# A change to a kernel

A Trainium2 kernel in raw Bass. Each change is traced through the code before it is run; then its result is given, and at the end why.

## The inputs

From the reference program:

~~~python
D_MODEL = 1024
BATCH = 1
SEQ = 256
DEPTH = 1
D_MIX = D_MODEL
D_CONV = D_MIX // 2
CONV_GROUPS = 8
CONV_GROUP_DIM = D_CONV // CONV_GROUPS
CONV_WIDTH = 3
GDN_HEADS = 4
GDN_HEAD_DIM = (D_MIX - D_CONV) // GDN_HEADS
GDN_WIDTH = GDN_HEADS * GDN_HEAD_DIM
GDN_CONV_WIDTH = 4
GDN_CHUNK = 64
D_FF = 2816
NORM_EPS = 1e-6
D_IN_PROJ = 3 * D_CONV + 4 * GDN_WIDTH + 2 * GDN_HEADS
CONV_DIM = 1024
CONV_KERNEL = 31
N_HEADS = 8
QK_NOPE_DIM = 128
QK_ROPE_DIM = 64
V_HEAD_DIM = 128
Q_LORA_RANK = 384
KV_LORA_RANK = 256
ROPE_THETA = 10000.0
Q_BLOCK = 128
D_FF_2 = 4 * D_MODEL
N_BRANCHES = 2
EPS = 1e-6
IN_WIDTHS = (2 * CONV_DIM, Q_LORA_RANK, KV_LORA_RANK, QK_ROPE_DIM, N_BRANCHES * D_MODEL)
IN_DIM = sum(IN_WIDTHS)
IN_SPLIT = tuple(int(v) for v in np.cumsum(IN_WIDTHS)[:-1])
_drawn_inputs = setup_inputs
def setup_inputs(seed=0):
    out = dict(first_inputs(seed))
    for name, value in second_inputs(seed + 1).items():
        if name != "x":
            out[name + "_2"] = value
    return out
def setup_inputs(seed=0):
    import zlib
    import numpy as np
    out = dict(_drawn_inputs(seed))
    spreads = {}
    factors = {'gdn_A_log': 3.783,
     'gdn_dt_bias': 8.0,
     'gdn_out_norm': 3.848,
     'ffn2_norm': 3.378,
     'b_ada_2': 3.886,
     'g_pre_mix_2': 7.503,
     'g_post_mix_2': 8.0,
     'g_pre_mlp_2': 8.0,
     'g_post_mlp_2': 8.0,
     'conv_b_2': 52.902,
     'conv_norm_g_2': 7.974,
     'conv_norm_b_2': 64.0,
     'q_norm_g_2': 8.0,
     'kv_norm_g_2': 8.0}
    for name, (base, spread) in spreads.items():
        noise = np.random.default_rng([zlib.crc32(name.encode()), seed]).standard_normal(out[name].shape)
        drawn = base * np.exp(spread * noise) if base else spread * noise
        out[name] = __import__('jax').numpy.asarray(drawn.astype(out[name].dtype))
    for name, factor in factors.items():
        out[name] = (out[name] * factor).astype(out[name].dtype)
    return out
~~~

## The kernel

This version passes the check below. Parts that the changes do not touch are left out, as marked.

~~~python
# ... lines 1 to 4 stand in the diff
F32 = mybir.dt.float32
F32R = mybir.dt.float32r
BF16 = mybir.dt.bfloat16
I32 = mybir.dt.int32
ACT = mybir.ActivationFunctionType
ALU = mybir.AluOpType
AX_X = mybir.AxisListType.X
P = 128
T = 256
D = 1024
KT = D // P
EPS = 1e-6
# ... lines 17 to 21 left out
CH = 128
# ... lines 23 to 25 left out
TAPS = 31
PAD = TAPS - 1
NH = 8
NOPE = 128
ROPE = 64
# ... lines 31 to 38 left out
ATT_SCALE = float((NOPE + ROPE) ** -0.5)
SLOTS = 3
SLAB = 2048
ADA_TILES = 6 * KT
# ... lines 43 to 46 left out
C = {}
# ... lines 48 to 50 left out
    C[_name] = _at
    _at += _width
N_CONST = _at
# ... lines 54 to 65 left out
STAGE_ROWS = tuple(_rows)
# ... lines 67 to 138 left out
SEQUENCES = {
    "x_high": (("n1_xh", 8), ("n2_xh", 8), ("mo_xh", 4), ("n3_xh", 8), ("h_xh", 8), ("c_xh", 8), ("h2_xh", 8)),
    "x_low": (("n1_xl", 8), ("n2_xl", 8), ("mo_xl", 4), ("n3_xl", 8), ("h_xl", 8), ("c_xl", 8), ("h2_xl", 8)),
    "y_high": (("lat_yh", 5), ("o_yh", 8), ("w_yh", 4)),
    "y_low": (("lat_yl", 5), ("o_yl", 8), ("w_yl", 4)),
# ... lines 144 to 146 left out
    "ffn_banks": (("ffn1_bank", 3), ("ffn2_bank", 3)),
    "sums": (("n1_stat", 1), ("n2_stat", 1), ("qk_stat", 1), ("short_stat", 1), ("o_stat", 1), ("n3_stat", 1),
             ("g_stat", 1), ("f_stat", 1), ("lat_stat", 1), ("ln_stat", 1), ("y_stat", 1), ("x3_stat", 1), ("z_stat", 1)),
# ... lines 150 to 157 stand in the diff
    "hidden": (("ffn1_h", FF_STEPS), ("ffn2_h", FF_STEPS), ("mlp_sq", MLP_STEPS)),
    "hidden_high": (("ffn1_fh", FF_STEPS), ("ffn2_fh", FF_STEPS), ("mlp_fh", MLP_STEPS)),
    "hidden_low": (("ffn1_fl", FF_STEPS), ("ffn2_fl", FF_STEPS), ("mlp_fl", MLP_STEPS)),
# ... lines 161 to 167 left out
PLAN = slab_plan()
SLAB_OF = {entry: s for s, entry in enumerate(PLAN)}
FIRST = {}
for _s, (_phase, _step) in enumerate(PLAN):
    FIRST.setdefault(_phase, _s)
N_SLABS = len(PLAN)
MIX_COL = [1536, 1792, 2048, 2304, 2560, 2816, -1, 512, 768, 1024, 1280, 0, 256, 3072, 3328]
QUERY_BANKS = ((0, 1), (3, 6), (4, 5))
KEY_BANKS, VALUE_BANKS = (7, 0, 1, 3), (6, 7, 0, 1)
# ... lines 177 to 182 stand in the diff
    phase, step = PLAN[s]
    if phase == "mix" and step == MIX_AB:
        return 2
    if phase == "lat" and step == 2:
# ... lines 187 to 200 left out
    def sync(self):
        self.engine.wait_ge(self.semaphore, self.n)
def slab_floats(s):
    phase, step = PLAN[s]
# ... lines 205 to 209 left out
def two_blocks(nc, a):
    with ExitStack() as ctx:
# ... lines 212 to 215 left out
        con = sb("con", [P, N_CONST])
# ... lines 217 to 219 left out
        resid = sb("resid", [P, KT, T])
        xh = sb("xh", [P, KT, T], F32R)
        xl = sb("xl", [P, KT, T], F32R)
# ... lines 223 to 225 left out
        ada = sb("ada", [P, ADA_TILES])
        mods = sb("mods", [P, 4, KT])
        c_act = sb("c_act", [P, KT])
        rstd = sb("rstd", [P, T])
        std = sb("std", [P, T])
# ... lines 231 to 237 left out
        att_col = sb("att_col", [P, 16])
        with ExitStack() as first:
            work1 = sb("work1", [P, 17600], where=first)
        yh = sb("yh", [P, KT, T], F32R)
        yl = sb("yl", [P, KT, T], F32R)
        work2 = sb("work2", [P, 13552])
        def tiles(ap, n):
            return ap.rearrange("p (n t) -> p n t", n=n)
        pt_mem = ada_raw[:, :, :].rearrange("p k m -> p (k m)")
        tap_mem = tiles(pt_mem[:, 6 * P:6 * P + 2 * T], 2)
        ps = [ctx.enter_context(nc.psum_tensor(f"ps{i}", [P, 512], F32)) for i in range(8)]
        def const(name, width, rows=P):
            return con[0:rows, C[name]:C[name] + width]
        ident, ones = const("ident", P), const("ones", P)
        eps, eps_sq = const("eps", 1), const("eps_sq", 1)
# ... lines 253 to 260 left out
        def pair(ap):
            return ap.rearrange("p (m t) -> p m t", m=2)
        def spread(ap, n):
            return ap.unsqueeze(1).to_broadcast([ap.shape[0], n, ap.shape[1]])
# ... lines 265 to 303 left out
        conv = tiles(w2(2048), KT)
        w_qn = w2(2048)
        qn = tiles(w_qn, KT)
# ... lines 307 to 313 left out
        kr_raw = w2(T)
        kr = w2(T)
        cosines = w2(T)
        sines = w2(T)
        stage = tiles(lt_mat[:, 0:5 * P], 5)
        lat = tiles(w_v[:, 0:5 * T], 5)
        lat_sq = tiles(w_qr[:, 0:5 * T], 5)
        v_sq = tiles(w_v, KT)
        ln_squares = tiles(w_qr, KT)
        f_squares = tiles(w_qr, KT)
# ... lines 324 to 329 stand in the diff
        prob_t = [pt_mem[:, n * 3 * P:(n + 1) * 3 * P] for n in range(2)]
        gate_mem = {"gate_b": tiles(con[:, N_CONST_BOTH:N_CONST_BOTH + KT * T], KT), "gate_a": qn}
        assert used["w1"] <= 17600 and used["w2"] <= 13552, used
# ... lines 333 to 337 left out
        def S(name):
            name = SHARED.get(name, (name, 0))[0]
            if name not in named:
                named[name] = sem("s_" + name)
            return named[name]
        def at(name, count):
            return S(name), count + SHARED.get(name, (name, 0))[1]
# ... lines 345 to 358 left out
        def _(sp):
# ... lines 360 to 365 left out
            def wide(s, slot_of, w, c0):
                free(s)
                sp.dma_start(slot(slot_of, KT), rows[w][:, :, bass.ds(c0, 256)]).then_inc(slot_loaded[slot_of % SLOTS], 16)
            def deep(s, slot_of, w, step):
                free(s)
                sp.dma_start(slot(slot_of, 2), rows[w][:, bass.ds(step * 2, 2), :]).then_inc(slot_loaded[slot_of % SLOTS], 16)
            def modulation(step):
                if not isinstance(step, int) or step:
                    sp.wait_ge(*at("ada_free", step))
                sp.dma_start(ada_raw[:, :, :], rows["w_ada_2"][:, :, bass.ds(step * 256, 256)]).then_inc(S("ada_loaded"), 16)
# ... lines 376 to 432 left out
            for n, c0 in enumerate(MIX_COL):
                s = FIRST["mix"] + n
                if n == MIX_AB:
                    free(s)
                    dst = raw[:, s % SLOTS, 0:KT * P].rearrange("p (k m) -> p k m", k=KT)
# ... lines 438 to 449 left out
            for s in range(FIRST["glu"], FIRST["mlp_in"]):
# ... lines 451 to 463 left out
                elif phase == "uq":
                    free(s)
                    for k in range(3):
# ... lines 467 to 469 left out
                        else:
                            dst, src = dst.rearrange("p (h c) -> p h c", h=NH), uq[:, k, :, NOPE:NOPE + ROPE]
                        sp.dma_start(dst, src).then_inc(slot_loaded[s % SLOTS], 16)
                else:
                    free(s)
                    for k in range(2):
                        dst = slot(s, 2)[:, k, :].rearrange("p (h c) -> p h c", h=NH)
# ... lines 477 to 496 left out
        def _(pool):
# ... lines 498 to 528 left out
            pool.dma_start(con[:, N_CONST_FIRST:], a["table"][:, N_CONST_FIRST:]).then_inc(S("con_rest"), 16)
# ... lines 530 to 535 left out
            for k in range(3):
                for t in range(4):
                    dst = cc if k == 0 else g_row
                    ins = pool.tensor_scalar(dst[:, t, :], mpad[:, t, k:k + T], col("conv_short_w", 4 * k + t), 0.0, ALU.mult,
# ... lines 540 to 548 left out
            pool.wait_ge(*at("mix_resid", 4))
# ... lines 550 to 555 left out
            def step(ins):
                ps_(ins)
                ps_.sync()
# ... lines 559 to 564 left out
            for dst, quarter, shift in ((sines, 0.0, 0.0), (cosines, 0.25, float(np.float32(np.pi / 2)))):
# ... lines 566 to 574 left out
                ins = pool.tensor_scalar(dst, dst, -lim, 0.0, ALU.max, ALU.add)
                if quarter:
                    ins.then_inc(S("angles"), 1)
# ... lines 578 to 581 left out
            for group in POOL_TILES:
                pool.wait_ge(*at("glu", group[-1] // 2 + 1))
                sums = conv[:, group[0]:group[-1] + 1, :]
                for k in range(TAPS):
                    for n, t in enumerate(group):
                        if k == 0:
                            ins = pool.tensor_scalar(conv[:, t, :], upad[:, t, 0:T], tap(0, t), col("conv_b_2", t), ALU.mult,
                                                     ALU.add)
                        else:
                            ins = pool.tensor_scalar(tap_mem[:, n, :], upad[:, t, k:k + T], tap(k, t), 0.0, ALU.mult, ALU.add)
                    ps_(ins)
                    ps_.sync()
                    if k:
                        ins = pool.tensor_tensor(sums, sums, tap_mem[:, 0:len(group), :], ALU.add)
                        if k < TAPS - 1:
                            ps_(ins)
# ... lines 598 to 612 stand in the diff
            def cast(s):
                act.wait_ge(slot_loaded[s % SLOTS], landed(s))
                if s >= SLOTS:
                    act.wait_ge(taken, s - SLOTS + 1)
                n = slab_floats(s)
                act.activation(wh[:, s % SLOTS, 0:n], raw[:, s % SLOTS, 0:n], ACT.Copy).then_inc(high_done, 1)
            def cast_in_loop(s, i, per, count):
                act.wait_ge(slot_loaded[s % SLOTS], i * (16 * count) + landed(s))
                act.wait_ge(taken, i * per + (s - SLOTS + 1))
                act.activation(wh[:, s % SLOTS, :], raw[:, s % SLOTS, :], ACT.Copy).then_inc(high_done, 1)
            def norm_in(n, ready, gain):
                for t in range(KT):
                    if t % 2 == 0:
                        act.wait_ge(*at(ready, t // 2 + 1))
                    act.activation(xh[:, t, :], resid[:, t, :], ACT.Copy, scale=col(gain, t)).then_inc(S(n + "_xh"), 1)
            def high_pair(n, ready, gain, b, high):
                act.wait_ge(*at(ready, b + 1))
                for t in (2 * b, 2 * b + 1):
                    act.activation(high[:, t, :], resid[:, t, :], ACT.Copy, scale=col(gain, t)).then_inc(S(n + "_xh"), 1)
            def square_pair(n, b):
                act.activation(sq[:, 2 * b:2 * b + 2, :], resid[:, 2 * b:2 * b + 2, :], ACT.Square).then_inc(S(n + "_sq"), 1)
            def root(n, src, dst, width):
                act.wait_ge(*at(n + "_stat", 1))
                act.activation(dst, src, ACT.Sqrt, scale=1.0 / width, bias=eps[0:dst.shape[0], :]).then_inc(S(n + "_std"), 1)
            def ffn(name):
                s0 = FIRST[name + "_gate"]
                def silu(count):
                    act.wait_ge(*at(name + "_gate", count))
                    act.activation(hid[:, 1, :], hid[:, 0, :], ACT.Silu).then_inc(S(name + "_silu"), 1)
                def round_hidden(count):
                    act.wait_ge(*at(name + "_h", count))
                    act.activation(fh[:, :, :], pair(hid[:, 3, :]), ACT.Copy).then_inc(S(name + "_fh"), 1)
# ... lines 645 to 656 left out
                if name == "ffn2":
                    act.wait_ge(*at("final_sq", 1))
                    act.activation(final_coef, final_sq, ACT.Sqrt, bias=eps).then_inc(S("final_coef"), 1)
                    act.wait_ge(*at("final_coef", 1))
            act.dma_start(con[:, 0:N_CONST_FIRST], a["table"][:, 0:N_CONST_FIRST]).then_inc(S("con"), 16)
# ... lines 662 to 665 left out
            for b in range(4):
                act.wait_ge(S(f"first_part{b}") if b < 3 else slot_loaded[0], 16)
                some = slice(512 * b, 512 * b + 512)
                act.activation(wh[:, 0, some], raw[:, 0, some], ACT.Copy).then_inc(S("high_part") if b < 3 else high_done, 1)
# ... lines 670 to 672 left out
                for t in (2 * b, 2 * b + 1):
                    act.activation(xh[:, t, :], turned_input(t), ACT.Copy, scale=col("ffn1_norm", t)).then_inc(S("n1_xh"), 1)
# ... lines 675 to 678 left out
            for b in (2, 3):
                act.wait_ge(*at("x_in", b + 1))
                act.activation(sq[:, 2 * b:2 * b + 2, :], resid[:, 2 * b:2 * b + 2, :], ACT.Square).then_inc(S("n1_sq_last"), 1)
# ... lines 682 to 729 left out
            for u in range(UNITS):
                act.activation(v_beta[:, u * P:(u + 1) * P], ps[2 + u // 4][:, (u % 4) * P:(u % 4 + 1) * P], ACT.Copy,
                               scale=cols[:, 8 + u:9 + u]).then_inc(S("v_nat"), 1)
# ... lines 733 to 736 left out
            for u in range(UNITS):
                dst = k_dec[:, u * P:(u + 1) * P] if u < 4 else k_be[:, (u - 4) * P:(u - 3) * P]
# ... lines 739 to 804 left out
            for n in range(3):
                cast(s + n + 3)
                act.wait_ge(taken, s + n + 1)
                bank = ps[4 + n % 2]
# ... lines 809 to 830 left out
            for n in range(3):
# ... lines 832 to 834 left out
                dst = qn[:, 4 * n:4 * n + 4, :] if n < 2 else qr_raw[:, :, :]
                for b in range(2):
                    act.activation(dst[:, 2 * b:2 * b + 2, :], pair(ps[QUERY_BANKS[n][b]][:, :]), ACT.Copy).then_inc(S("q"), 1)
# ... lines 838 to 840 left out
            for b, bank in enumerate(KEY_BANKS):
                act.activation(kn[:, 2 * b:2 * b + 2, :], pair(ps[bank][:, :]), ACT.Copy).then_inc(S("k"), 1)
# ... lines 843 to 845 left out
            for b, bank in enumerate(VALUE_BANKS):
                act.activation(v[:, b // 2, (b % 2) * 512:(b % 2 + 1) * 512], ps[bank][:, :], ACT.Copy).then_inc(S("v"), 1)
            def attn_exp(h):
# ... lines 849 to 851 left out
                for qt in range(2):
                    w = (qt + 1) * P
                    o = qt * P
                    act.activation(prob[h % 2][:, o:o + w], score[h % 2][:, o:o + w], ACT.Exp,
                                   scale=ATT_SCALE, bias=att_col[:, 8 * (h % 2) + 2 + qt:8 * (h % 2) + 3 + qt],
                                   accum_out=att_col[:, 8 * (h % 2) + 4 + qt:8 * (h % 2) + 5 + qt]).then_inc(S("att_exp"), 1)
# ... lines 858 to 863 left out
            def attn_probs(h):
                act.wait_ge(*at("att_turned", h + 1))
                act.activation(prob_t[h % 2], ps[(6, 3)[h % 2]][:, 0:3 * P], ACT.Copy).then_inc(S("att_pt"), 1)
            def attn_out(h):
# ... lines 868 to 870 left out
                act.activation(yh[:, h, :], head_out(h), ACT.Copy).then_inc(S("o_yh"), 1)
# ... lines 872 to 884 left out
            for b in range(4):
                act.wait_ge(*at("ln_cen", b + 1))
                act.activation(ln_squares[:, 2 * b:2 * b + 2, :], conv[:, 2 * b:2 * b + 2, :], ACT.Square).then_inc(S("ln_sq"), 1)
# ... lines 888 to 894 left out
            act.activation(std[:, :], std[:, :], ACT.Sqrt, scale=1.0 / D, bias=eps).then_inc(S("f_std"), 1)
            cast(s + 4)
            for t in range(KT):
                act.wait_ge(*at("ln_n", t // 2 + 1))
                act.activation(conv[:, t, :], conv[:, t, :], ACT.Silu, scale=col("conv_norm_g_2", t),
                               bias=col("conv_norm_b_2", t)).then_inc(S("ln_silu"), 1)
                act.wait_ge(*at("ln_silu", t + 1))
                act.activation(xh[:, t, :], conv[:, t, :], ACT.Copy).then_inc(S("c_xh"), 1)
                if t == 3:
                    cast(s + 5)
            cast(s + 6)
            for n in range(4):
                cast(FIRST["conv_out"] + n + 3)
                act.wait_ge(*at("mixed", n + 1))
                act.activation(yh[:, 2 * n:2 * n + 2, :], kn[:, 2 * n:2 * n + 2, :], ACT.Copy).then_inc(S("w_yh"), 1)
# ... lines 910 to 929 stand in the diff
                act.activation(fh[:, :, :], pair(hid[:, 0, :]), ACT.Square).then_inc(S("mlp_fh"), 1)
            cast(s0 + 3)
            square(1)
            with act.Fori(0, (MLP_STEPS - 1) // SLOTS - 1) as i:
# ... lines 934 to 939 left out
            for k in range(MLP_STEPS - SLOTS, MLP_STEPS):
                s = s0 + 2 * k - 1
                if s + 3 < N_SLABS:
                    cast(s + 3)
                act.wait_ge(taken, s + 2)
                square(k + 1)
                if s + 4 < N_SLABS:
                    cast(s + 4)
# ... lines 948 to 958 stand in the diff
            def sub(s):
                n = slab_floats(s)
                dve.wait_ge(high_done, s + 1)
                dve.tensor_tensor(wl[:, s % SLOTS, 0:n], raw[:, s % SLOTS, 0:n], wh[:, s % SLOTS, 0:n].bitcast(F32),
                                  ALU.subtract).then_inc(low_done, 1)
            def sub_in_loop(s, i, per):
                dve.wait_ge(high_done, i * per + (s + 1))
                dve.tensor_tensor(wl[:, s % SLOTS, :], raw[:, s % SLOTS, :], wh[:, s % SLOTS, :].bitcast(F32),
                                  ALU.subtract).then_inc(low_done, 1)
            def low_tiles(n, gain, tiles_of, high, low):
                for t in tiles_of:
                    dve.wait_ge(*at(n + "_xh", t + 1))
                    dve.scalar_tensor_tensor(low[:, t, :], resid[:, t, :], col(gain, t), high[:, t, :].bitcast(F32),
                                             ALU.mult, ALU.subtract).then_inc(S(n + "_xl"), 1)
            def inverse(n, dst, src):
                dve.wait_ge(*at(n + "_std", 1))
                dve.reciprocal(dst, src).then_inc(S(n + "_rstd"), 1)
                dve.wait_ge(*at(n + "_rstd", 1))
# ... lines 977 to 994 left out
            def ffn(name, n):
                s0 = FIRST[name + "_gate"]
                gate_bank, up_bank = FF_BANKS[name]
                def gate(s, count):
                    dve.wait_ge(taken, s + 1)
                    scaled(pair(hid[:, 0, :]), ps[gate_bank]).then_inc(S(name + "_gate"), 1)
                def up(s, count):
                    dve.wait_ge(taken, s + 1)
                    scaled(pair(hid[:, 2, :]), ps[up_bank]).then_inc(S(name + "_up"), 1)
                def hidden(count):
                    dve.wait_ge(*at(name + "_silu", count))
                    dve.wait_ge(*at(name + "_up", count))
                    dve.tensor_tensor(hid[:, 3, :], hid[:, 1, :], hid[:, 2, :], ALU.mult).then_inc(S(name + "_h"), 1)
                def rest(count):
                    dve.wait_ge(*at(name + "_fh", count))
                    dve.tensor_tensor(fl[:, :, :], pair(hid[:, 3, :]), fh[:, :, :].bitcast(F32), ALU.subtract)\
                        .then_inc(S(name + "_fl"), 1)
# ... lines 1012 to 1014 left out
                if name == "ffn1":
                    dve.wait_ge(*at("vec_turned", 2))
                    for g in range(4):
                        ins = dve.tensor_copy(vec[:, g * P:g * P + STAGE_ROWS[g]], ps[6][:, g * P:g * P + STAGE_ROWS[g]])
                    ins.then_inc(S("vec"), 1)
# ... lines 1020 to 1063 left out
                dve.tensor_copy(resid[:, 2 * b:2 * b + 2, :], pair(ps[b][:, :])).then_inc(S("x_in"), 1)
# ... lines 1065 to 1315 left out
            dve.tensor_tensor(kr, kr, hid[:, 2, 0:T], ALU.add).then_inc(S("kr"), 1)
# ... lines 1317 to 1350 left out
            def centre():
# ... lines 1352 to 1354 left out
                for b in range(4):
                    dve.tensor_tensor(conv[:, 2 * b:2 * b + 2, :], conv[:, 2 * b:2 * b + 2, :], spread(rstd[:, :], 2),
                                      ALU.subtract).then_inc(S("ln_cen"), 1)
            sub(SLAB_OF["gate_b", 3] + 3)
            attn_max(0)
            for h in range(NH + 3):
# ... lines 1361 to 1368 left out
                if h == NH - 1:
                    convolve(len(taps_left))
                    dve.wait_ge(*at("long_conv", len(POOL_TILES)))
                    dve.tensor_copy(att_col[:, 0:1], att_col[:, 0:1]).then_inc(S("conv_done"), 1)
# ... lines 1373 to 1392 left out
            for t in range(KT):
                dve.wait_ge(*at("c_xh", t + 1))
                dve.tensor_tensor(xl[:, t, :], conv[:, t, :], xh[:, t, :].bitcast(F32), ALU.subtract).then_inc(S("c_xl"), 1)
# ... lines 1396 to 1403 left out
            def low_mixed(n):
                dve.wait_ge(*at("w_yh", n + 1))
                dve.tensor_tensor(yl[:, 2 * n:2 * n + 2, :], kn[:, 2 * n:2 * n + 2, :], yh[:, 2 * n:2 * n + 2, :].bitcast(F32),
                                  ALU.subtract).then_inc(S("w_yl"), 1)
            for n in range(4):
                s = FIRST["conv_out"] + n
                dve.wait_ge(taken, s + 1)
                st(dve.tensor_tensor(pair(hid[:, n, :]), pair(ps[4 + n % 2][:, :]), gate_mem["gate_a"][:, 2 * n:2 * n + 2, :],
# ... lines 1412 to 1414 left out
                dve.tensor_tensor(kn[:, 2 * n:2 * n + 2, :], kn[:, 2 * n:2 * n + 2, :], pair(hid[:, n, :]), ALU.add)\
                    .then_inc(S("mixed"), 1)
                if n < 3:
                    sub(s + 3)
                dve.wait_ge(*at("mixed", n + 1))
                low_mixed(n)
            sub(FIRST["conv_out"] + 3 + 3)
            for n in range(3):
                sub(FIRST["w_out"] + n + 3)
            def gained(n, src, gain, done):
# ... lines 1425 to 1456 stand in the diff
                dve.tensor_scalar(hid[:, 0, :], ps[4][:, :], 0.0, None, ALU.max).then_inc(S("mlp_relu"), 1)
            def rest(count):
                dve.wait_ge(*at("mlp_relu", count))
                dve.tensor_tensor(hid[:, 1, :], hid[:, 0, :], hid[:, 0, :], ALU.mult).then_inc(S("mlp_sq"), 1)
                dve.wait_ge(*at("mlp_sq", count))
                dve.wait_ge(*at("mlp_fh", count))
                dve.tensor_tensor(fl[:, :, :], pair(hid[:, 1, :]), fh[:, :, :].bitcast(F32), ALU.subtract)\
                    .then_inc(S("mlp_fl"), 1)
            def last_gate():
                g, r = VECS["b_ada_2"]
                gate = slice(2 * ADA_EARLY, ADA_TILES)
                dve.wait_ge(*at("ada_taken", ADA_STEPS))
                st(dve.tensor_tensor(ada[:, gate], ps[7][:, gate], vec[:, g * P + r + 2 * ADA_EARLY:g * P + r + ADA_TILES], ALU.add))
                st.sync()
                g, r = VECS["g_post_mlp_2"]
# ... lines 1472 to 1479 stand in the diff
                    relu(i * 6 + s)
                    sub_in_loop(s + 3, i, 6)
                    rest(i * 3 + (r + 2))
                    sub_in_loop(s + 4, i, 6)
            for k in range(MLP_STEPS - SLOTS, MLP_STEPS):
# ... lines 1485 to 1488 left out
                rest(k + 1)
                if s + 4 < N_SLABS:
                    sub(s + 4)
                if k == MLP_STEPS - 2:
                    last_gate()
# ... lines 1494 to 1501 stand in the diff
                     by_tile=False):
                slab = s if slab is None else slab
                pe.wait_ge(low_done, s + 1)
                n = KT * P * m_tiles
                h, l = (w[:, slab % SLOTS, 0:n].rearrange("p (k m) -> p k m", k=KT) for w in (wh, wl))
                order = [(m, k) for k in inputs for m in range(m_tiles)] if by_tile else \
                    [(m, k) for m in range(m_tiles) for k in inputs]
                for m, k in order:
                    if tile_ready is not None and m == 0:
                        pe.wait_ge(*at(tile_ready, tile_base(k)))
                    for j, (w, r) in enumerate(((h, x), (h, y), (l, x))):
                        mm = pe.matmul(bank[:, m * T:(m + 1) * T], w[:, k, m * P:(m + 1) * P], r[:, k, :],
                                       start=(m == 0 and k == 0 and j == 0), stop=(k == KT - 1 and j == 2),
                                       skip_group_check=True)
                if inputs[-1] == KT - 1:
                    mm.then_inc(taken, 1)
# ... lines 1518 to 1534 left out
            def deep(s, slab=None):
# ... lines 1536 to 1538 left out
                for k in range(2):
                    for m in range(KT):
                        for w, r in ((h, fh), (h, fl), (l, fh)):
                            mm = pe.matmul(ps[m // 2][:, (m % 2) * T:(m % 2 + 1) * T], w[:, k, m * P:(m + 1) * P], r[:, k, :],
                                           start=False, stop=False, skip_group_check=True)
                mm.then_inc(taken, 1)
            def clear_sums():
                for b in range(4):
                    pe.matmul(ps[b][:, :], zero[0:1, 0:P], zero[0:1, :], start=True, stop=True, skip_group_check=True)
            def column_sums(n, src, k_tiles, out, ready, signal=True, by_pair=False):
                pe.wait_ge(*at(*ready))
                for k in range(k_tiles):
                    if by_pair and k % 2 == 0 and k:
                        pe.wait_ge(*at(ready[0], ready[1] + k // 2))
# ... lines 1553 to 1561 stand in the diff
            def modulate(step):
                pe.wait_ge(*at("ada_free", step + 1))
                for m in range(2):
                    mm = pe.matmul(ps[7][:, bass.ds(step * 2 + m, 1)], ada_sum[:, m * P:(m + 1) * P], ones[:, 0:1], start=True,
                                   stop=True, skip_group_check=True)
# ... lines 1567 to 1574 left out
            def ffn(name, n, high, low, prev_free):
# ... lines 1576 to 1582 left out
                if name == "ffn1":
# ... lines 1584 to 1588 left out
                    pe.wait_ge(*at("x_in", 4))
# ... lines 1590 to 1631 left out
            pe.wait_ge(*at("con", 16))
# ... lines 1633 to 1659 left out
            def row_sums(n, name, tile_of, count, bank, ready):
                pe.wait_ge(*at(*ready))
                sel = const(name, 8 * count).rearrange("p (t r) -> p t r", r=8)
                for t in range(count):
                    mm = pe.matmul(bank[0:8, 0:T], sel[:, t, :], sq[:, tile_of + t, :], start=(t == 0), stop=(t == count - 1),
                                   skip_group_check=True)
# ... lines 1666 to 1748 left out
            for h in range(HEADS):
                mm = pe.matmul(unit(ps[1], h), unit(k_be, h), unit(tt_mat, HEADS + h), start=(h == 0), stop=True,
                               skip_group_check=True)
# ... lines 1752 to 1761 left out
            for h in range(HEADS):
                pe.matmul(unit(ps[1], h), unit(tt_mat, HEADS + h), unit(v_beta, HEADS + h), start=(h == 0), stop=False,
                          skip_group_check=True)
# ... lines 1765 to 1768 left out
            for h in range(HEADS):
                pe.matmul(unit(ps[2], h), unit(state, h), q_n[:, h, CH:2 * CH], start=(h == 0), stop=False, skip_group_check=True)
                mm = pe.matmul(unit(ps[2], h), unit(v_new, HEADS + h), unit(at_mat, HEADS + h), start=False, stop=True,
                               skip_group_check=True)
# ... lines 1773 to 1782 left out
            wide(s_out + 2, ps[MIX_OUT_BANKS[2]], xh, xl, inputs=range(KT // 2))
            for n in range(4):
                wide(s_out + n, ps[MIX_OUT_BANKS[n]], xh, xl, "mo_xl" if n == 0 else None, lambda k: k // 2 + 1,
                     inputs=range(KT // 2 if n < 3 else 0, KT))
            pe.wait_ge(*at("mix_resid", 3))
            ffn("ffn2", "n3", yh, yl, ("mix_resid", 4))
            for k in range(KT):
# ... lines 1790 to 1796 stand in the diff
                    pe.wait_ge(*at("glu", n - 1))
                wide(s, ps[4 + 2 * (n % 2)], xh, xl, "h_xl" if n == 0 else None, one, by_tile=(n == 0))
                wide(s + 1, ps[5 + 2 * (n % 2)], xh, xl)
                if n == 0:
                    column_sums("f", lambda k: f_squares[:, k, :], KT, ps[1][:, 0:T], ("f_sq", 1), by_pair=True)
# ... lines 1802 to 1818 left out
            pe.matmul(ps[7][:, 0:T], swap, kr_raw, start=True, stop=True).then_inc(S("kr_swap"), 1)
# ... lines 1820 to 1822 left out
            for n in range(3):
# ... lines 1824 to 1828 left out
                for m in range(4):
                    for k in range(3):
                        if n == 0 and m == 0:
                            pe.wait_ge(*at("lat_yl", k + 1))
                        for j, (w, r) in enumerate(((h, yh), (h, yl), (l, yh))):
                            mm = pe.matmul(ps[QUERY_BANKS[n][m // 2]][:, (m % 2) * T:(m % 2 + 1) * T], w[:, k, m * P:(m + 1) * P],
                                           r[:, k, :], start=(m % 2 == 0 and k == 0 and j == 0), stop=(k == 2 and j == 2),
                                           skip_group_check=True)
# ... lines 1837 to 1841 left out
            pe.wait_ge(*at("kr", 1))
            h, l = (w[:, s % SLOTS, :].rearrange("p (k m) -> p k m", k=2) for w in (wh, wl))
            for m in range(NH):
                for k in range(2):
                    for j, (w, r) in enumerate(((h, yh), (h, yl), (l, yh))):
                        mm = pe.matmul(ps[KEY_BANKS[m // 2]][:, (m % 2) * T:(m % 2 + 1) * T], w[:, k, m * P:(m + 1) * P],
                                       r[:, 3 + k, :], start=(m % 2 == 0 and k == 0 and j == 0), stop=(k == 1 and j == 2),
                                       skip_group_check=True)
            mm.then_inc(taken, 1)
            pe.wait_ge(*at("q", 6))
            for b in range(2):
                pe.matmul(pair(ps[4 + b][:, :]), swap, qr_raw[:, 2 * b:2 * b + 2, :], start=True, stop=True).then_inc(S("q_swap"), 1)
            pe.wait_ge(low_done, s + 2)
            h, l = (w[:, (s + 1) % SLOTS, :].rearrange("p (k m) -> p k m", k=2) for w in (wh, wl))
            for b, bank in enumerate(VALUE_BANKS):
                tk, half = b // 2, b % 2
# ... lines 1858 to 1864 left out
            def scores(h):
                if h >= 2:
                    pe.wait_ge(*at("att_max", h - 1))
                bank, off = ps[h % 2], ROPE * (h % 2)
# ... lines 1869 to 1884 left out
            def weigh(h):
# ... lines 1886 to 1888 left out
                bank = head_out(h)
                pe.matmul(bank[:, 0:T], v[:, 0, h * P:(h + 1) * P], prob_t[h % 2][:, 0:T], start=True, stop=False,
                          skip_group_check=True)
                pe.matmul(bank[:, P:T], v[:, 1, h * P:(h + 1) * P], prob_t[h % 2][:, T:T + P], start=False, stop=True,
                          skip_group_check=True).then_inc(S("att_o"), 1)
# ... lines 1894 to 1898 left out
            for h in range(NH + 2):
# ... lines 1900 to 1910 left out
                if h == NH:
                    pe.wait_ge(*at("conv_done", 1))
                    for k in range(KT):
                        mm = pe.matmul(ps[0][:, 0:T], ones, conv[:, k, :], start=(k == 0), stop=(k == KT - 1),
                                       skip_group_check=True)
                    mm.then_inc(S("ln_mean"), 1)
            def four(phase, x, y, freed, first=None, base=one, start_free=None, between=None):
                for n in range(4):
                    if n < 2 and start_free:
                        pe.wait_ge(*at(*start_free[n]))
                    if n >= 2:
                        pe.wait_ge(*at(freed, n - 1))
                    wide(FIRST[phase] + n, ps[4 + n % 2], x, y, first if n == 0 else None, base)
                    if between:
                        between(n)
            def norm_sums(n):
                if n == 0:
                    pe.wait_ge(*at("att_max", NH))
                    column_sums("ln", lambda k: ln_squares[:, k, :], KT, ps[1][:, 0:T], ("ln_sq", 1), by_pair=True)
            four("attn_out", yh, yl, "mixed_b", "o_yl", one, start_free=(("o_yl", 7), ("logits", 8)), between=norm_sums)
            four("conv_out", xh, xl, "mixed", "c_xl", one, start_free=(("mixed_b", 3), ("mixed_b", 4)))
            def y_sums(n):
                for b in ((), (0,), (1,), (2, 3))[n]:
                    pe.wait_ge(*at("y_sq", b + 1))
                    for k in (2 * b, 2 * b + 1):
                        mm = pe.matmul(ps[6][:, 0:T], ones, v_sq[:, k, :], start=(k == 0), stop=(k == KT - 1),
                                       skip_group_check=True)
# ... lines 1938 to 1949 stand in the diff
                    pe.wait_ge(*at("mlp_relu", i * 3 + (r + 1)))
                    wide(i * 6 + s, ps[4], xh, xl, slab=s)
                    pe.wait_ge(*at("mlp_fl", i * 3 + (r + 1)))
                    deep(i * 6 + (s + 1), slab=s + 1)
                modulate(i + ADA_EARLY)
            for k in range(ADA_MLP * SLOTS + 1, MLP_STEPS):
                s = s0 + 2 * k - 1
                pe.wait_ge(*at("mlp_relu", k))
                wide(s, ps[4], xh, xl)
# ... lines 1959 to 1963 left out
            for m in range(KT):
                for k in range(2):
                    for w, r in ((h, fh), (h, fl), (l, fh)):
                        mm = pe.matmul(ps[m // 2][:, (m % 2) * T:(m % 2 + 1) * T], w[:, k, m * P:(m + 1) * P], r[:, k, :],
# ... lines 1968 to 1979 stand in the diff
        "final_norm", "c_2", "positions_2", "w_ada_2", "b_ada_2", "g_pre_mix_2", "g_post_mix_2", "g_pre_mlp_2",
        "g_post_mlp_2", "w_in_2", "conv_w_2", "conv_b_2", "conv_norm_g_2", "conv_norm_b_2", "w_conv_out_2",
        "q_norm_g_2", "w_uq_2", "kv_norm_g_2", "w_ukv_2", "w_attn_out_2", "w_out_2", "w_mlp_in_2", "w_mlp_out_2"]
def kernel(**inputs):
    import concourse.bacc as bacc
    from concourse.bass_utils import run_bass_kernel_spmd
# ... lines 1986 to 1993 left out
~~~

## The check

Each version is built for the chip and then run in the instruction-level simulator with its race detector on. The run must end, and the outputs must be finite and agree with the reference within bounds. A version can fail by a data race, a semaphore race, a deadlock, NaN or inf, wrong values, a read of memory that it has not written, or a refusal by the build. The simulator fills memory that was never written with NaN and refuses most reads of bytes that still belong to an earlier tile.

## Change 1, to the kernel above

~~~diff
--- before.py
+++ after.py
@@ -1,4 +1,5 @@
 from contextlib import ExitStack
+import math
 import numpy as np
 import concourse.bass as bass
 from concourse import mybir
@@ -150,8 +151,8 @@
     "roots": (("n1_std", 1), ("n2_std", 1), ("qk_std", 1), ("short_std", 1), ("o_std", 1), ("n3_std", 1),
               ("g_std", 1), ("lat_std", 2), ("ln_std", 1), ("f_std", 1), ("y_std", 1), ("x3_std", 1), ("z_std", 1)),
     "inverses": (("n1_rstd", 1), ("n2_rstd", 1), ("qk_rstd", 1), ("short_rstd", 1), ("o_rstd", 1), ("n3_rstd", 1),
-                 ("g_rstd", 1), ("ln_rstd", 1), ("f_rstd", 1), ("y_rstd", 1), ("x3_rstd", 1), ("z_rstd", 1)),
-    "resid_ready": (("x_in", 4), ("ffn1_resid", 4), ("mix_resid", 4), ("ffn2_resid", 4), ("x3", 3), ("x4", 3)),
+                 ("g_rstd", 1), ("ln_rstd", 1), ("f_rstd", 1), ("y_rstd", 1), ("z_rstd", 1)),
+    "resid_ready": (("x_in", 4), ("ffn1_resid", 4), ("mix_resid", 4), ("ffn2_resid", 4), ("x3", 4)),
     "hidden_gate": (("ffn1_gate", FF_STEPS), ("ffn2_gate", FF_STEPS), ("mlp_relu", MLP_STEPS)),
     "hidden_up": (("ffn1_up", FF_STEPS), ("ffn2_up", FF_STEPS)),
     "hidden_silu": (("ffn1_silu", FF_STEPS), ("ffn2_silu", FF_STEPS)),
@@ -177,6 +178,7 @@
 CONV_BANK = 2
 MIX_AB = 6
 MIX_OUT_BANKS = (5, 4, 2, 3)
+TURN_BANKS = (4, 5, 7, 0)
 OUT_ORDER = ((0, 0), (0, 1), (1, 0), (1, 1))
 FF_BANKS = {"ffn1": (4, 5), "ffn2": (5, 4)}
 def slab_dmas(s):
@@ -324,6 +326,9 @@
         def scaled_input(t):
             return ps[t % 4][:, t // 4 * T:(t // 4 + 1) * T]
         final_sq, final_coef = att_col[:, 0:KT], att_col[:, KT:2 * KT]
+        root_y_col, root_z_col, inv_y_col, inv_z_col = (att_col[:, 2 * n:2 * n + 2] for n in range(4))
+        table_touch = att_col[:, 15:16]
+        y_eps, z_eps, scale_m = kr, kr_raw, ps[6][:, T:2 * T]
         upad_out = w_qr.rearrange("p (a n) -> p a n", a=2)
         score = [hid[:, n, 0:3 * P] for n in range(2)]
         prob = [hid[:, 2 + n, 0:3 * P] for n in range(2)]
@@ -598,15 +603,8 @@
                             ps_.sync()
                         else:
                             ins.then_inc(S("long_conv"), 1)
-            def add_last(name, tag):
-                pool.wait_ge(*at(name + "_gained", 4))
-                pool.wait_ge(*at(name + "_rstd", 1))
-                step(pool.tensor_tensor(qn[:, 6:8, :], qn[:, 6:8, :], spread(rstd[:, :], 2), ALU.mult))
-                pool.tensor_tensor(resid[:, 6:8, :], resid[:, 6:8, :], qn[:, 6:8, :], ALU.add).then_inc(S(tag), 1)
-            add_last("y", "x3_last")
             with pool.Fori(0, ADA_MLP) as i:
                 modulation(i + ADA_EARLY)
-            add_last("z", "x4_last")
         @block.scalar
         def _(act):
             st = Steps(act, s_astep)
@@ -910,20 +908,30 @@
             for n in range(4):
                 s = FIRST["w_out"] + n
                 act.wait_ge(taken, s + 1)
-                act.activation(conv[:, 2 * n:2 * n + 2, :], pair(ps[4 + n % 2][:, :]), ACT.Copy).then_inc(S("y"), 1)
-                act.wait_ge(*at("y", n + 1))
-                act.activation(v_sq[:, 2 * n:2 * n + 2, :], conv[:, 2 * n:2 * n + 2, :], ACT.Square).then_inc(S("y_sq"), 1)
+                act.activation(v_sq[:, 2 * n:2 * n + 2, :], pair(ps[4 + n % 2][:, :]), ACT.Square).then_inc(S("y_sq"), 1)
                 if n < 3:
                     cast(s + 3)
+                if n == 2:
+                    act.activation(table_touch, eps, ACT.Sqrt)
             root("y", ps[6][:, 0:T], std[:, :], D)
+            act.wait_ge(*at("y_std", 1))
+            act.activation(y_eps, std[:, :], ACT.Square, scale=math.sqrt(D // P * EPS)).then_inc(S("y_eps"), 1)
             for b in range(4):
-                act.wait_ge(*(at("x3", b + 1) if b < 3 else at("x3_last", 1)))
+                act.wait_ge(*at("x3", b + 1))
                 act.activation(v_sq[:, 2 * b:2 * b + 2, :], resid[:, 2 * b:2 * b + 2, :], ACT.Square).then_inc(S("x3_sq"), 1)
-            root("x3", ps[7][:, 0:T], std[:, :], D)
-            cast(FIRST["w_out"] + 3 + 3)
+            act.wait_ge(*at("x3_stat", 1))
+            act.activation(scale_m, ps[7][:, 0:T], ACT.Sqrt, scale=1.0 / D).then_inc(S("x3_std"), 1)
+            act.activation(z_eps, ps[7][:, 0:T], ACT.Square, scale=math.sqrt(D // P * EPS) / D).then_inc(S("z_eps"), 1)
+            act.wait_ge(*at("y_rstd", 1))
             for t in range(KT):
                 act.wait_ge(*at("h2_f", t + 1))
-                act.activation(xh[:, t, :], qn[:, t, :], ACT.Identity, bias=ada[:, 24 + t:25 + t]).then_inc(S("h2_xh"), 1)
+                act.activation(xh[:, t, :], qn[:, t, :], ACT.Copy).then_inc(S("h2_xh"), 1)
+                if t % 2:
+                    half, tk = OUT_ORDER[t // 2]
+                    act.wait_ge(*at("x3_turned", t // 2 + 1))
+                    act.activation(upad_out[:, tk, half * 512:(half + 1) * 512], ps[t // 2][:, :], ACT.Copy,
+                                   scale=inv_y_col[:, tk:tk + 1]).then_inc(S("x3_kept"), 1)
+            cast(FIRST["w_out"] + 3 + 3)
             s0 = FIRST["mlp_in"]
             def square(count):
                 act.wait_ge(*at("mlp_relu", count))
@@ -948,11 +956,8 @@
             for n in range(4):
                 act.wait_ge(*at("z_bank", n + 1))
                 act.activation(v_sq[:, 2 * n:2 * n + 2, :], pair(ps[n][:, :]), ACT.Square).then_inc(S("z_sq"), 1)
-            root("z", ps[6][:, 0:T], std[:, :], D)
-            for n, (half, tk) in enumerate(OUT_ORDER):
-                act.wait_ge(*at("turned", n + 1))
-                act.activation(upad_out[:, tk, half * 512:(half + 1) * 512], ps[4 + n % 2 + 2 * (n // 2)][:, :], ACT.Copy)\
-                    .then_inc(S("out_ready"), 1)
+            act.wait_ge(*at("z_stat", 1))
+            act.activation(root_z_col, ps[6][:, 0:2], ACT.Sqrt, scale=1.0 / D).then_inc(S("z_std"), 1)
         @block.vector
         def _(dve):
             st = Steps(dve, s_vstep)
@@ -1425,32 +1430,33 @@
                 for t in (2 * n, 2 * n + 1):
                     ins = dve.tensor_scalar(qn[:, t, :], src(t), mods[:, gain, t:t + 1], None, ALU.mult)
                 ins.then_inc(S(done), 1)
-            def add_normed(tag, done):
-                dve.wait_ge(*at(done, 4))
-                for b in range(3):
-                    both = slice(2 * b, 2 * b + 2)
-                    st(dve.tensor_tensor(qn[:, both, :], qn[:, both, :], spread(rstd[:, :], 2), ALU.mult))
-                    st.sync()
-                    dve.tensor_tensor(resid[:, both, :], resid[:, both, :], qn[:, both, :], ALU.add).then_inc(S(tag), 1)
             for n in range(4):
-                dve.wait_ge(*at("y", n + 1))
-                gained(n, lambda t: conv[:, t, :], 1, "y_gained")
-            inverse("y", rstd[:, :], std[:, :])
-            add_normed("x3", "y_gained")
-            dve.wait_ge(*at("x3_last", 1))
-            inverse("x3", rstd[:, :], std[:, :])
-            dve.wait_ge(*at("x3", 3))
-            for n in range(KT + 2):
+                dve.wait_ge(*at("y_sq", n + 1))
+                gained(n, lambda t: ps[4 + n % 2][:, (t % 2) * T:(t % 2 + 1) * T], 1, "y_gained")
+            dve.wait_ge(*at("y_gained", 4))
+            dve.wait_ge(*at("y_std", 1))
+            for b in range(4):
+                both = slice(2 * b, 2 * b + 2)
+                st(dve.tensor_tensor(resid[:, both, :], resid[:, both, :], spread(std[:, :], 2), ALU.mult))
+                st.sync()
+                dve.tensor_tensor(resid[:, both, :], resid[:, both, :], qn[:, both, :], ALU.add).then_inc(S("x3"), 1)
+            dve.wait_ge(*at("y_col", 1))
+            dve.reciprocal(inv_y_col, tiles(ps[5][:, 0:2 * P], 2)[:, :, 0]).then_inc(S("y_rstd"), 1)
+            dve.wait_ge(*at("x3", 4))
+            for t in range(KT):
+                ins = dve.tensor_scalar(qn[:, t, :], resid[:, t, :], mods[:, 2, t:t + 1], None, ALU.mult)
+            st(ins)
+            st.sync()
+            dve.wait_ge(*at("x3_std", 1))
+            for n in range(KT + 1):
                 if n < KT:
-                    dve.scalar_tensor_tensor(qn[:, n, :], resid[:, n, :], mods[:, 2, n:n + 1], rstd[:, :], ALU.mult, ALU.mult)\
+                    dve.scalar_tensor_tensor(qn[:, n, :], scale_m, ada[:, 24 + n:25 + n], qn[:, n, :], ALU.mult, ALU.add)\
                         .then_inc(S("h2_f"), 1)
-                t = n - 2
+                t = n - 1
                 if t < 0:
                     continue
                 dve.wait_ge(*at("h2_xh", t + 1))
-                dve.scalar_tensor_tensor(xl[:, t, :], qn[:, t, :], ada[:, 24 + t:25 + t], xh[:, t, :].bitcast(F32), ALU.add,
-                                         ALU.subtract).then_inc(S("h2_xl"), 1)
-            sub(FIRST["w_out"] + 3 + 3)
+                dve.tensor_tensor(xl[:, t, :], qn[:, t, :], xh[:, t, :].bitcast(F32), ALU.subtract).then_inc(S("h2_xl"), 1)
             s0 = FIRST["mlp_in"]
             def relu(s):
                 dve.wait_ge(taken, s + 1)
@@ -1472,8 +1478,9 @@
                 st(dve.tensor_tensor(mods[:, 3, :], ada[:, gate], vec[:, g * P + r:g * P + r + KT], ALU.mult))
                 st.sync()
             relu(s0)
+            sub(s0 + 2)
+            rest(1)
             sub(s0 + 3)
-            rest(1)
             with dve.Fori(0, (MLP_STEPS - 1) // SLOTS - 1) as i:
                 for r in range(SLOTS):
                     s = s0 + 1 + 2 * r
@@ -1494,8 +1501,14 @@
             for n in range(4):
                 dve.wait_ge(*at("z_sq", n + 1))
                 gained(n, lambda t: ps[t // 2][:, (t % 2) * T:(t % 2 + 1) * T], 3, "z_gained")
-            inverse("z", rstd[:, :], std[:, :])
-            add_normed("x4", "z_gained")
+            dve.wait_ge(*at("z_std", 1))
+            dve.reciprocal(inv_z_col, root_z_col).then_inc(S("z_rstd"), 1)
+            dve.wait_ge(*at("z_rstd", 1))
+            for n, (half, tk) in enumerate(OUT_ORDER):
+                dve.wait_ge(*at("turned", n + 1))
+                dst = upad_out[:, tk, half * 512:(half + 1) * 512]
+                dve.scalar_tensor_tensor(dst, ps[TURN_BANKS[n]][:, :], inv_z_col[:, tk:tk + 1], dst, ALU.mult, ALU.add)\
+                    .then_inc(S("out_ready"), 1)
         @block.tensor
         def _(pe):
             def wide(s, bank, x, y, tile_ready=None, tile_base=0, slab=None, m_tiles=2, inputs=range(KT),
@@ -1553,9 +1566,9 @@
                     mm = pe.matmul(out, ones, src(k), start=(k == 0), stop=(k == k_tiles - 1), skip_group_check=True)
                 if signal:
                     mm.then_inc(S(n + "_stat"), 1)
-            def keep_busy(count):
-                for n in range(count):
-                    pe.matmul(ps[4 + n % 2][:, 0:T], ones, con[:, C["levels"]:C["levels"] + T], start=True, stop=True,
+            def keep_busy(count, bank):
+                for _ in range(count):
+                    pe.matmul(ps[bank][:, 0:T], ones, con[:, C["levels"]:C["levels"] + T], start=True, stop=True,
                               skip_group_check=True)
             def one(k):
                 return k + 1
@@ -1790,7 +1803,7 @@
                 pe.wait_ge(*at("fg_sq", k + 1))
                 mm = pe.matmul(ps[6][:, 0:T], ones, qn[:, k, :], start=(k == 0), stop=(k == KT - 1), skip_group_check=True)
             mm.then_inc(S("g_stat"), 1)
-            keep_busy(11)
+            keep_busy(11, 4)
             for n in range(4):
                 s = FIRST["glu"] + 2 * n
                 if n >= 2:
@@ -1938,12 +1951,38 @@
                 if n == 3:
                     mm.then_inc(S("y_stat"), 1)
             pe.wait_ge(*at("ln_rstd", 1))
-            four("w_out", yh, yl, "y", "w_yl", lambda k: k // 2 + 1, start_free=(("mixed", 3), ("mixed", 4)), between=y_sums)
-            column_sums("x3", lambda k: v_sq[:, k, :], KT, ps[7][:, 0:T], ("x3_sq", 1), by_pair=True)
+            four("w_out", yh, yl, "y_gained", "w_yl", lambda k: k // 2 + 1, start_free=(("mixed", 3), ("mixed", 4)), between=y_sums)
+            keep_busy(3, 0)
+            pe.wait_ge(*at("y_gained", 4))
+            pe.wait_ge(*at("y_std", 1))
+            for tk in range(2):
+                mm = pe.transpose(ps[5][:, tk * P:(tk + 1) * P], std[:, tk * P:(tk + 1) * P], ident)
+            mm.then_inc(S("y_col"), 1)
+            pe.wait_ge(*at("y_eps", 1))
+            pe.matmul(ps[7][:, 0:T], ones, y_eps, start=True, stop=False, skip_group_check=True)
+            def x3_sums(b):
+                pe.wait_ge(*at("x3_sq", b + 1))
+                for k in (2 * b, 2 * b + 1):
+                    mm = pe.matmul(ps[7][:, 0:T], ones, v_sq[:, k, :], start=False, stop=(k == KT - 1), skip_group_check=True)
+                if b == 3:
+                    mm.then_inc(S("x3_stat"), 1)
+            def turn_x3(n):
+                half, tk = OUT_ORDER[n]
+                pe.wait_ge(*at("x3", 2 * half + 2))
+                for t in range(4 * half, 4 * half + 4):
+                    mm = pe.transpose(ps[n][:, (t % 4) * P:(t % 4 + 1) * P], resid[:, t, tk * P:(tk + 1) * P], ident)
+                mm.then_inc(S("x3_turned"), 1)
+            x3_sums(0)
+            x3_sums(1)
+            turn_x3(0)
+            x3_sums(2)
+            x3_sums(3)
+            for n in range(1, 4):
+                turn_x3(n)
             s0 = FIRST["mlp_in"]
-            pe.wait_ge(*at("y", 4))
+            wide(s0, ps[4], xh, xl, "h2_xl", one, by_tile=True)
+            pe.wait_ge(*at("x3_kept", 4))
             clear_sums()
-            wide(s0, ps[4], xh, xl, "h2_xl", one)
             with pe.Fori(0, ADA_MLP) as i:
                 for r in range(SLOTS):
                     s = s0 + 1 + 2 * r
@@ -1968,12 +2007,21 @@
                                        start=False, stop=False, skip_group_check=True)
                 if m % 2:
                     mm.then_inc(S("z_bank"), 1)
-            column_sums("z", lambda k: v_sq[:, k, :], KT, ps[6][:, 0:T], ("z_sq", 1), by_pair=True)
+            pe.wait_ge(*at("z_eps", 1))
+            for tk in range(2):
+                pe.matmul(ps[6][:, tk:tk + 1], z_eps[:, tk * P:(tk + 1) * P], ones[:, 0:1], start=(tk == 0), stop=False,
+                          skip_group_check=True)
+            for k in range(KT):
+                if k % 2 == 0:
+                    pe.wait_ge(*at("z_sq", k // 2 + 1))
+                for tk in range(2):
+                    mm = pe.matmul(ps[6][:, tk:tk + 1], v_sq[:, k, tk * P:(tk + 1) * P], ones[:, 0:1], start=False,
+                                   stop=(k == KT - 1), skip_group_check=True)
+            mm.then_inc(S("z_stat"), 1)
             for n, (half, tk) in enumerate(OUT_ORDER):
                 for t in range(4 * half, 4 * half + 4):
-                    pe.wait_ge(*(at("x4", t // 2 + 1) if t < 6 else at("x4_last", 1)))
-                    mm = pe.transpose(ps[4 + n % 2 + 2 * (n // 2)][:, (t % 4) * P:(t % 4 + 1) * P],
-                                      resid[:, t, tk * P:(tk + 1) * P], ident)
+                    pe.wait_ge(*at("z_gained", t // 2 + 1))
+                    mm = pe.transpose(ps[TURN_BANKS[n]][:, (t % 4) * P:(t % 4 + 1) * P], qn[:, t, tk * P:(tk + 1) * P], ident)
                 mm.then_inc(S("turned"), 1)
 _INS = ["x", "ffn1_norm", "ffn1_w_in", "ffn1_w_out", "mix_norm", "w_mix_in", "conv_short_w", "conv_out_norm",
         "gdn_conv_w", "gdn_A_log", "gdn_dt_bias", "gdn_out_norm", "w_mix_out", "ffn2_norm", "ffn2_w_in", "ffn2_w_out",
~~~

### Trace

1. Hunks in order.
   - `import math`.
   - SEQUENCES: `x3_rstd` and `x4` dropped, `x3` becomes 4.
   - `TURN_BANKS = (4, 5, 7, 0)`.
   - New views: `root_z_col`, `inv_y_col`, `inv_z_col`, `table_touch` in `att_col`; `y_eps` = `kr`, `z_eps` = `kr_raw`, `scale_m` = ps[6][:, 256:512].
   - Pool: both `add_last` blocks gone.
   - Scalar: squares straight from ps[4]/ps[5], a touch Sqrt, `y_eps`, `scale_m`, `z_eps`, copies to `upad_out`, `cast(w_out+6)` moved after the h2 loop, z root as a [P,2] column.
   - Vector: gains from PSUM, resid scaled by `std`, new h2, `sub(s0 + 2)` moved, output written by DVE.
   - Tensor: `keep_busy(count, bank)`, std transposes to ps[5], x3 sums in ps[7], x3 transposes to ps[0..3], late `clear_sums`, z sums in ps[6][:, 0:2], final transposes of `qn`.

2. Is the algebra the same? Let r = `std` = sqrt(mean y² + eps).
   - resid becomes X = resid·r + g·y = r·x3.
   - `y_eps` is r²·8·EPS per partition. The `ones` matmul sums 128 of them, giving D·EPS·r². ps[7]/D is then mean X² + EPS·r² = M², with M = r·rms(x3).
   - qn = X·mods2 + M·ada, which is M·h2. Relu is homogeneous for M > 0, so the square gives M²·hidden and the banks hold M²·z.
   - `z_eps` = (ps7·sqrt(8·EPS)/D)² = 8·EPS·M⁴, summed to D·EPS·M⁴. That is the eps needed for M²·z.
   - The output is X/r plus g·z' times `inv_z_col`. The values agree.

3. Shared counts. `y_std`, `x3_std`, `z_std` come from ACT in the listed order. `y_rstd`, `z_rstd` come from DVE, adjacent once `x3_rstd` is gone. `x3` is incremented four times by DVE only. `x3_stat` lies between `y_stat` and `z_stat`, all on PE. The bases match.

4. w_out banks. PE n=2 rewrites ps[4] after `at("y_gained", 1)`. DVE posts that after `y_sq` 1, which ACT posts on its Square of ps[4]. So both readers are finished, and they never overlap in the bank. For n=3 it is ps[5] and `y_gained` 2. `y_sums` at n=3 needs `y_sq` 4, hence `taken` for slab w_out+3, already issued by PE. DVE's write of qn follows its own gate_a reads. Closed.

5. Does `keep_busy(3, 0)` overwrite a read of ps[0]? The last printed user is `ln_mean`. PE has waited on `ln_rstd` 1 and `c_xl`, both downstream of its reader. The con operand may hold gate values by then, but the result is discarded: `turn_x3(0)` overwrites ps[0] on the same engine. Closed.

6. The std column. PE waits `y_gained` 4 and `y_std` 1, then transposes `std` to ps[5][:, 0:256], after every reader of ps[5]. DVE waits `y_col` and reads `[:, :, 0]`, shape [P,2], columns 0 and 128. All rows of std are equal, so each token gets its own root. `inv_y_col` is `att_col[:, 4:6]`. Attention's use of it ended before w_out, and ACT waits `y_rstd` before using it as scale.

7. Can this stretch deadlock? DVE posts x3 1..4 before waiting for `y_col`, and PE reaches that transpose after `y_gained` 4 and `y_std`. ACT posts `y_eps`, then x3_sq 1..4. PE runs sums 0 and 1, turn 0, sums 2 and 3, turns 1..3. None needs h2. ACT at t=1 waits `x3_turned` 1, at t=7 waits 4; all are reachable before PE blocks on `h2_xl`. DVE issues h2_f n+1 before waiting h2_xh n. At n=8 it finishes tile 7. No cycle.

8. ps[6] and ps[7]. ACT reads ps[6][:, 0:T] for the root after `y_stat`, then writes `scale_m` after `x3_stat`. PE has no write there then. DVE waits `x3_std`, and `scalar_tensor_tensor` has only one PSUM tensor, qn being SBUF. This fits the rule in the Trainium skill's PSUM page on a single PSUM tensor input, and an fp32 ScalarE write to PSUM is legal. `z_eps` reads ps[7]. The next PE write there is `modulate`, after `x3_kept` 4, posted later by ACT, whose queue the PSUM page calls strict FIFO. `last_gate` reads only columns written in the loop.

9. `kr` and `kr_raw`: is an old reader open? Scores and the swap finished before attn_out, and ACT arrives after `y_stat`. Both are full [P, T] fp32 views, since `kr_raw` already feeds a full `swap` matmul. `y_eps` is read after its wait; `z_eps` after `at("z_eps", 1)`.

10. v_sq and upad_out. x3 squares overwrite v_sq after `y_stat`, so the y sums have read it; z squares come after `x3_stat`. `upad_out` is w_qr, whose printed aliases (`f_squares`, `ln_squares`, `lat_sq`) are read far earlier, and the MLP uses hid, fh, fl. The DVE update at the end reads bytes ACT wrote under `x3_kept`; PE waited for 4 of these before the matmuls whose `taken` DVE waits on. Ordered.

11. ps[0..3]. `turn_x3(n)` fills ps[n] once x3 reaches 2 or 4. ACT reads ps[t//2] with the same OUT_ORDER entry. `clear_sums` follows `x3_kept` 4. `wide(s0)` comes before it but uses ps[4], free since `y_gained` 3. With by_tile, the only start is m=0, k=0, j=0, issued first, so m=1 meets clear bits and overwrites.

12. Moved slab work. ACT now casts s0+2 after h2, waiting `taken` ≥ s0, satisfied by w_out+3. It then casts s0+3 with `taken` ≥ s0+1. DVE: relu(s0), sub(s0+2) at high_done s0+3, rest(1), sub(s0+3). rest(1) needs `mlp_fh` 1, from `square(1)`, which needs `mlp_relu` 1 (given) and cast(s0+3), needing `taken` s0+1. PE's slab s0 needs low_done s0+1, reached by the three subs before w_out (the last is w_out+5 = s0+1). deep(s0+2) needs low_done s0+3, given before rest(1) finishes. Counts stay in slab order into the loop's `sub_in_loop(s0+4)`.

13. Pool now enters modulation earlier. Could it touch ada_raw while attention uses `pt_mem`? Its body is left out. `modulate` reads only `ada_sum`. The removed Pool waits concerned resid and qn; no printed line ties them to ada memory. Unseen, not a finding.

14. z tail. ps[6]: start at tk=0 clears the bank's bits, tk=1 overwrites column 1, and later matmuls add. `scale_m` was read long before. The Sqrt without bias has the same call form as the biasless Square and Silu. Turn banks: ps[4] after the last relu, ps[5] idle, ps[7] after last_gate, ps[0] for n=3 after `z_gained` 4, which follows both readers. PE reads qn after `z_gained`. DVE waits `turned` and uses one PSUM operand. `out_ready` is now wholly from DVE.

15. `table_touch` writes column 15 while no printed line reads `att_col` there. Its input `eps` was loaded at the start. Closed.

16. Nothing found fails. The riskiest new access is `scale_m` in the bank shared with the y and z sums; `dve.wait_ge(*at("x3_std", 1))` closes its read, and the z sums come behind `z_bank`. Remaining risk sits in left-out Pool and SP lines. The forecast is that the check passes.

Verdict before the run: it passes the check (chance of passing: 85 in 100).

### Result

The version deadlocked.

~~~text
DeadlockException: Deadlock detected!
simulate(): machine quiescent with 16 timeline(s) still parked — deadlock:
  core 0 I-1609: parked on SemWait { wait: SyncWait { sync_type: semaphore, id: 105, ant_name: Some("taken"), wait_mode: sem_ge_imm, wait_value: Some(120), wait_reg: None }, receive_overhead_ns: 8 }
  core 0 I-2873: parked on SemWait { wait: SyncWait { sync_type: semaphore, id: 103, ant_name: Some("high_done"), wait_mode: sem_ge_imm, wait_value: Some(123), wait_reg: None }, receive_overhead_ns: 7 }
  core 0 I-6851: parked on SemWait { wait: SyncWait { sync_type: semaphore, id: 252, ant_name: Some("s_y_gained"), wait_mode: sem_ge_imm, wait_value: Some(1), wait_reg: None }, receive_overhead_ns: 12 }
[cut]
~~~

## Trying a fix

The message, cut after three waits, names no engines. PE's wait is `s_y_gained` at 1, before `wide` for w_out+2. The other numbers fit w_out = 117: `taken` 120 is w_out+3, which ACT awaits at n = 2; `high_done` 123 is w_out+6, which `sub(w_out+5)` awaits on DVE. DVE runs its three subs before the first `gained`; the last needs ACT's cast of w_out+5, hence `taken` 120, which PE posts only after `y_gained` 1. The ring closes. Change 1 set it off by replacing `"y"`, an ACT count, with `"y_gained"`, a DVE count, in `four("w_out", ...)`. A repair that keeps PE's `y_gained` wait must post each gain before the sub whose cast needs it. Interleaving keeps the direct PSUM reads; restoring `"y"` would free banks before DVE reads them.

~~~diff
--- before.py
+++ after.py
@@ -1425,6 +1425,4 @@
                 low_mixed(n)
             sub(FIRST["conv_out"] + 3 + 3)
-            for n in range(3):
-                sub(FIRST["w_out"] + n + 3)
             def gained(n, src, gain, done):
                 for t in (2 * n, 2 * n + 1):
@@ -1434,4 +1432,6 @@
                 dve.wait_ge(*at("y_sq", n + 1))
                 gained(n, lambda t: ps[4 + n % 2][:, (t % 2) * T:(t % 2 + 1) * T], 1, "y_gained")
+                if n < 3:
+                    sub(FIRST["w_out"] + n + 3)
             dve.wait_ge(*at("y_gained", 4))
             dve.wait_ge(*at("y_std", 1))
~~~

DVE now posts `y_gained` n+1 before `sub(w_out+n+3)`, and ACT posts `y_sq` n+1 before the matching cast, so PE can reach w_out+2 and w_out+3. Slab order and the `low_done` total stay the same, and w_out+2 is still split beforehand. No buffer or semaphore is added. The remaining risk is a second fault in the untested tail: the new roots, the turned banks, numerical bounds, or left-out loader lines. The closed ring weighs more. Chance of passing: 86 in 100.

The patched version passed the check.

The run confirms that moving the three subs behind the gains opens the ring, and that the tail shows no second fault; the patched version was not run on a chip. The patch cures the fault. It gives up running `sub` for w_out+3 and w_out+4 ahead of the first gain. Only the sub of w_out+5 had to follow `y_gained` 1, so moving that one alone looks sufficient, though untested.

## Why change 1 failed

The rule comes from the code: each engine waits in its own program order, and these waits form a cycle. Before the change ACT posted `"y"` without waiting for DVE's gains, so the same block of subs was harmless. A chip would hang too (not run). The Trainium skill's page on debugging hangs names an unsatisfiable set of waits as a cause.

The trace in hindsight. Step 4 went wrong. It wrote that "DVE posts that after `y_sq` 1" and closed the bank reuse. That order holds, but the step took the `y_gained` wait as reachable without listing what DVE must pass first, although `for n in range(3): sub(FIRST["w_out"] + n + 3)` is printed just ahead of `gained`.

Step 7 asked about deadlock only from the `x3` stretch onward, beyond the point where the engines park.

Step 12 counted "the three subs before w_out". They precede DVE's gains in program order, but they cannot all complete before PE's w_out matmuls. Its slab equality w_out+5 = s0+1 is right, as w_out has four slabs.

Step 16's "Nothing found fails" falls with step 4. The patched version ran to the end.

To carry over. When a change moves the event that frees a PSUM bank from one engine's semaphore to another's, list every wait the new poster must pass before its first increment. Follow each one back to see whether it needs the matmul now being held.
